# A change to a kernel

A Trainium2 kernel in Tile for eight cores. Each change is traced through the code before it is run; then its result is given, and at the end why.

## The inputs

From the reference program:

~~~python
D_MODEL = 2048
BATCH = 1
SEQ = 256
DEPTH = 1
CHUNK = 64
N_MIXERS = 2
EPS = 1e-6
GLA_HEADS = 4
GLA_KEY_WIDTH = D_MODEL // 2
GLA_VAL_WIDTH = D_MODEL
GLA_DK = GLA_KEY_WIDTH // GLA_HEADS
GLA_DV = GLA_VAL_WIDTH // GLA_HEADS
GLA_GATE_RANK = 16
GLA_GATE_TEMP = 16.0
GLA_IN_WIDTH = 2 * GLA_KEY_WIDTH + 2 * GLA_VAL_WIDTH + GLA_GATE_RANK
S5_WIDTH = D_MODEL // 2
S5_GROUP = 16
S5_GROUPS = S5_WIDTH // S5_GROUP
S5_STATE = 64
S5_DT_MIN = 1e-3
S5_DT_MAX = 1e-1
S5_EIG_CLIP = -1e-4
MLP_HIDDEN = 4 * D_MODEL
kernel_name = "hybrid_gla_s5_stream_block"
~~~

The reference program's inputs, by name, type and shape, before any split over the cores:

~~~text
x: bfloat16 [1, 256, 2048]
gla_norm: bfloat16 [1, 2048]
gla_w_in: bfloat16 [1, 2048, 6160]
gla_w_gate_up: bfloat16 [1, 16, 1024]
gla_b_gate: bfloat16 [1, 1024]
gla_o_norm: bfloat16 [1, 512]
gla_w_out: bfloat16 [1, 2048, 2048]
s5_norm: bfloat16 [0, 2048]
s5_w_in: bfloat16 [0, 2048, 1024]
s5_lam_re: bfloat16 [0, 64, 64]
s5_lam_im: bfloat16 [0, 64, 64]
s5_log_dt: bfloat16 [0, 64]
s5_b_re: bfloat16 [0, 64, 64, 16]
s5_b_im: bfloat16 [0, 64, 64, 16]
s5_c_re: bfloat16 [0, 64, 16, 64]
s5_c_im: bfloat16 [0, 64, 16, 64]
s5_d: bfloat16 [0, 1024]
s5_w_out: bfloat16 [0, 1024, 4096]
mlp_norm: bfloat16 [1, 2048]
mlp_w_up: bfloat16 [1, 2048, 8192]
mlp_w_down: bfloat16 [1, 8192, 2048]
final_norm: bfloat16 [2048]
~~~

## The kernel

This version passes the check below.

~~~python
import concourse.bass as bass
from concourse import mybir
BF = mybir.dt.bfloat16
F32 = mybir.dt.float32
AF = mybir.ActivationFunctionType
ALU = mybir.AluOpType
ET = mybir.EngineType
EIGHT = ("core_a", "core_b", "hbm")
HEAD = ("core_a", "core_b")
EPS = 1e-6
LN16 = 2.772588722239781
D = 2048
NP = 4
W = 256 // NP
def input_shard_spec():
    return {
        "gla_w_gate_up": (None, None, HEAD),
        "gla_b_gate": (None, HEAD),
        "gla_o_norm": (None, "hbm"),
        "gla_w_out": (None, None, EIGHT),
        "mlp_norm": (None, EIGHT),
        "mlp_w_up": (None, None, EIGHT),
        "mlp_w_down": (None, EIGHT, None),
        "final_norm": (EIGHT,),
    }
def kernel(tc, ins, outs):
    nc = tc.nc
    G = [list(range(8))]
    PE, V, A, P, SP = nc.tensor, nc.vector, nc.scalar, nc.gpsimd, nc.sync
    with tc.sbuf_pool(name="sb", bufs=1) as sb, tc.psum_pool(name="ps", bufs=8) as ps:
        def tile(shape, dt, name, bufs=None):
            if bufs is None:
                return sb.tile(shape, dt, name=name)
            return sb.tile(shape, dt, name=name, tag=name.rstrip("0123456789_"), bufs=bufs)
        def bank(name):
            return ps.tile([128, 512], F32, name=name, tag="bank")
        def behind(inst, gate):
            if gate is not None:
                tc.add_manual_dep(
                    inst.ins, gate.ins.name,
                    mybir.DependencyInfo(mybir.DependencyClass.Sync, mybir.DependencyReason.DATA), reason="gate",
                )
        every_z = [tile([128, 8, 129], F32, f"every_z{t}") for t in range(2)]
        every_h = [tile([128, 8, 129], F32, f"every_h{t}") for t in range(2)]
        recv = [[tile([128, 8, W], BF, f"recv{t}_{n}") for n in range(NP)] for t in range(2)]
        every_k = [tile([128, 8, 132], F32, f"every_k{t}") for t in range(2)]
        every_fa = [tile([128, 8, 96], F32, f"every_fa{t}") for t in range(2)]
        every_fb = [tile([128, 8, 36], F32, f"every_fb{t}") for t in range(2)]
        flat = every_k + every_z + every_h + every_fa + every_fb + recv[0] + recv[1]
        with tc.collective(
            replica_groups=G, shared_outs=[x[:] for x in flat], sems=10 + 2 * NP
        ) as cc, tc.manual_schedule():
            sems = list(cc.sems)
            def gather(dst, src, pattern):
                s = sems.pop()
                inc = cc.remote_dma_broadcast_einops(dst[:], src, remote_sem=s, repeat=pattern)
                cc.wait_inc(s, inc, acquire=[dst[:]])
            def scatter(dst, src, pattern):
                s = sems.pop()
                inc = cc.remote_dma_broadcast_einops(dst[:], src, remote_sem=s, rearrange=pattern)
                cc.wait_inc(s, inc, acquire=[dst[:]])
            x_sb = [tile([128, D], BF, f"big{t}", 2) for t in range(2)]
            ws = tile([128, 16, 256], BF, "ws")
            wg = tile([128, 16, 16], BF, "wg")
            wv = tile([128, 16, 256], BF, "wv")
            wr = tile([128, 16, 256], BF, "wr")
            wo = tile([128, 16, 256], BF, "wo")
            wu = tile([128, 16, 1024], BF, "wu")
            wd = tile([128, 8, 2048], BF, "wd")
            gvec = tile([16, 128], BF, "gvec")
            vecs = tile([4, 128], BF, "vecs")
            wgu = tile([17, 256], BF, "wgu")
            fin = tile([128, 256], BF, "fin")
            x = ins["x"]
            A.dma_start(out=gvec[:], in_=ins["gla_norm"][0, :].rearrange("(k p) -> k p", p=128))
            A.preload_act_table_set("natural_log_exp_and_others")
            A.dma_start(out=wgu[0:16, :], in_=ins["gla_w_gate_up"][0])
            A.dma_start(out=wgu[16:17, :], in_=ins["gla_b_gate"][:, :])
            A.dma_start(out=vecs[0:2, :], in_=ins["mlp_norm"][0, :].rearrange("(k p) -> k p", p=128))
            A.dma_start(out=vecs[2:4, :], in_=ins["gla_o_norm"][0, :].rearrange("(k p) -> k p", p=128))
            for i in range(2):
                cs = slice(1024 * i, 1024 * i + 1024)
                SP.dma_start(out=x_sb[0][:, cs], in_=x[0, 0:128, cs])
            win = ins["gla_w_in"][0].rearrange("(k p) c -> p k c", p=128)
            SP.dma_start(out=wg[:], in_=win[:, :, 6144:6160])
            SP.dma_start(out=x_sb[1][:], in_=x[0, 128:256, :])
            pid = SP.partition_id()
            soff = SP.snap((pid // 2) * 256 + ((pid % 2) * (-1024) + 1024))
            voff = SP.snap(pid * 256)
            def load_win(w, off):
                for i in range(2):
                    ks = slice(8 * i, 8 * i + 8)
                    SP.dma_start(out=w[:, ks, :], in_=win[:, ks, bass.ds(off, 256)])
            load_win(ws, soff)
            load_win(wv, voff + 2048)
            load_win(wr, voff + 4096)
            wov = ins["gla_w_out"][0].rearrange("(k p) c -> p k c", p=128)
            def load_wo(i, gate=None):
                ks = slice(8 * i, 8 * i + 8)
                behind(SP.dma_start(out=wo[:, ks, :], in_=wov[:, ks, :]), gate)
            wuv = ins["mlp_w_up"][0].rearrange("(k p) c -> p k c", p=128)
            wdv = ins["mlp_w_down"][0].rearrange("(k p) c -> p k c", p=128)
            def load_wu(c, i, gate=None):
                ks, cs = slice(8 * i, 8 * i + 8), slice(c * 256, c * 256 + 256)
                behind(SP.dma_start(out=wu[:, ks, cs], in_=wuv[:, ks, cs]), gate)
            def load_wd(m, gate=None):
                behind(SP.dma_start(out=wd[:, m, :], in_=wdv[:, m, :]), gate)
            ident = tile([128, 128], BF, "ident")
            ones = tile([128, 512], BF, "ones")
            suf = tile([128, 128], BF, "suf")
            ind = tile([128, 2], BF, "ind")
            eps = tile([128, 1], F32, "eps")
            V.memset(ones[:], 1.0)
            pv = V.partition_id()
            pair = V.snap((pv // 2) * 2)
            odd = V.snap(pv % 2)
            col = V.snap(pv * 256)
            V.memset(eps[:], EPS)
            P.affine_select(out=ident[:], in_=ones[:, 0:128], pattern=[[-1, 128]], compare_op=ALU.is_equal, fill=0.0, base=0, channel_multiplier=1)
            P.affine_select(out=suf[:], in_=ones[:, 0:128], pattern=[[-1, 128]], compare_op=ALU.is_gt, fill=0.0, base=0, channel_multiplier=1)
            P.memset(suf[64:128, 0:64], 0.0)
            P.memset(ind[:], 0.0)
            P.memset(ind[0:64, 0:1], 1.0)
            P.memset(ind[64:128, 1:2], 1.0)
            table = tile([128, 2, 2], F32, "table")
            P.memset(table[:, 0, 0:1], 1.0 / 16.0)
            P.memset(table[:, 0, 1:2], 0.0)
            P.memset(table[:, 1, 0:1], 0.0)
            P.memset(table[:, 1, 1:2], -LN16)
            sel = tile([128, 1, 2], F32, "sel")
            V.tensor_copy(sel[:], table[:, bass.ds(odd, 1), :])
            nh = [0]
            def heat(n):
                nh[0] += 1
                b = bank(f"heat{nh[0]}")
                for i in range(n):
                    PE.matmul(b[:], lhsT=ones[:, 0:128], rhs=ones[:], start=True, stop=True)
            heat(4)
            def rstd(out, ms, power=-0.5, scale=1.0, name="r"):
                l = tile([128, out.shape[1]], F32, f"ln_{name}")
                A.activation(l[:], ms, AF.Ln, bias=eps[:], scale=scale)
                return A.activation(out, l[:], AF.Exp, scale=power)
            def columns(src, n, name):
                b = bank(f"{name}p")
                bb = b[:].bitcast(BF)
                PE.transpose(bb[:, 0:n], src[:], ident[0:n, 0:n])
                o = tile([128, n], F32, name)
                V.tensor_copy(o[:], bb[:, 0:n])
                return o
            gcol = columns(gvec, 16, "gcol")
            xT = [tile([128, 16, 128], BF, f"xT{t}") for t in range(2)]
            rs1, bc = [None] * 2, [None] * 2
            tbs = {}
            def turn(t, hh):
                tb = bank(f"tp{t}{hh}")
                tbv = tb[:].bitcast(BF).rearrange("p (k q) -> p k q", k=8)
                for k in range(8):
                    kk = hh * 8 + k
                    PE.transpose(tbv[:, k, :], x_sb[t][:, kk * 128 : kk * 128 + 128], ident[:])
                tbs[t, hh] = tbv
            def evac(t, a, b):
                hh, n = a // 8, b - a
                V.tensor_tensor(
                    xT[t][:, a:b, :], tbs[t, hh][:, a - 8 * hh : b - 8 * hh, :],
                    gcol[:, a:b].unsqueeze(2).to_broadcast([128, n, 128]), ALU.mult,
                )
            msx = [tile([128, 2], F32, f"msx{t}") for t in range(2)]
            def square(t, i):
                junk = tile([128, 1024], BF, f"junk{t}{i}", 1)
                A.activation(junk[:], x_sb[t][:, 1024 * i : 1024 * i + 1024], AF.Square, scale=float(D) ** -0.5, accum_out=msx[t][:, i : i + 1])
            def stat(t):
                ms = tile([128, 1], F32, f"ms{t}")
                P.tensor_tensor(ms[:], msx[t][:, 0:1], msx[t][:, 1:2], ALU.add)
                rs1[t] = tile([128, 1], F32, f"rs1_{t}")
                rstd(rs1[t][:], ms[:], name=f"x{t}")
            def rows(t):
                hi = tile([128, 128], BF, f"dh{t}")
                lo = tile([128, 128], BF, f"dl{t}")
                V.tensor_scalar(hi[:], ident[:], rs1[t][:], None, ALU.mult)
                V.scalar_tensor_tensor(lo[:], ident[:], rs1[t][:], hi[:], ALU.mult, ALU.subtract)
                b = bank(f"bc{t}")
                PE.matmul(b[:, 0:128], lhsT=ones[:, 0:128], rhs=hi[:], start=True, stop=False)
                PE.matmul(b[:, 0:128], lhsT=ones[:, 0:128], rhs=lo[:], start=False, stop=True)
                bc[t] = tile([128, 128], F32, f"bc{t}")
                A.activation(bc[t][:], b[:, 0:128], AF.Copy)
            def proj(t, w, n, name, b=None, ks=range(16)):
                b = b or bank(name)
                for k in ks:
                    PE.matmul(b[:, 0:n], lhsT=xT[t][:, k, :], rhs=w[:, k, :], start=(k == 0), stop=(k == 15))
                return b
            def projT(t, w, b, j):
                bv = b[:, j * 128 : j * 128 + 128]
                for k in range(16):
                    PE.matmul(bv, lhsT=w[:, k, j * 128 : j * 128 + 128], rhs=xT[t][:, k, :], start=(k == 0), stop=(k == 15))
                return bv
            vS, sT, la = [None] * 2, [None] * 2, [None] * 2
            msgk = [tile([128, 132], F32, f"msgk{t}") for t in range(2)]
            mine, qT, dec, fac = [None] * 2, [None] * 2, [None] * 2, [None] * 2
            def gates1(t):
                b = proj(t, wg, 16, f"pg{t}")
                gl = tile([128, 16], BF, f"gl{t}")
                A.activation(gl[:], b[:, 0:16], AF.Copy, scale=rs1[t][:])
                return gl
            def gates2(t, gl):
                tb = bank(f"glT{t}")
                tbb = tb[:].bitcast(BF)
                PE.transpose(tbb[0:16, 0:128], gl[:], ident[:])
                glT = tile([17, 128], BF, f"glTs{t}")
                P.memset(glT[:], 1.0)
                V.tensor_copy(glT[0:16, :], tbb[0:16, 0:128])
                return glT
            us = {}
            def gates3a(t, glT):
                u = bank(f"u{t}")
                PE.matmul(u[:, 0:256], lhsT=glT[:], rhs=wgu[:], start=True, stop=True)
                us[t] = u
            def gates3b(t):
                u = us[t]
                e = tile([128, 256], F32, f"e{t}")
                A.activation(e[:], u[:, 0:256], AF.Abs)
                A.activation(e[:], e[:], AF.Exp, scale=-1.0)
                A.activation(e[:], e[:], AF.Ln, bias=1.0)
                la[t] = tile([128, 256], BF, f"la{t}")
                V.scalar_tensor_tensor(la[t][:], u[:, 0:256], 0.0, e[:], ALU.min, ALU.subtract)
            def gates4(t):
                s = bank(f"s{t}")
                PE.matmul(s[:, 0:256], lhsT=suf[:], rhs=la[t][:], start=True, stop=True)
                for j in range(2):
                    PE.matmul(s[:, 256 + 2 * j : 258 + 2 * j], lhsT=la[t][:, j * 128 : j * 128 + 128], rhs=ind[:], start=True, stop=True)
                fac[t] = tile([128, 256], F32, f"fac{t}")
                A.activation(fac[t][:], s[:, 0:256], AF.Exp, scale=sel[:, 0, 0:1], bias=sel[:, 0, 1:2])
                A.activation(msgk[t][:, 128:132], s[:, 256:260], AF.Exp, scale=1.0 / 16.0)
            def send_k(t, b):
                last = V.scalar_tensor_tensor(msgk[t][:, 0:128].bitcast(BF), b[:, 0:256], rs1[t][:], fac[t][:], ALU.mult, ALU.mult)
                gather(every_k[t], msgk[t][:], "R p f -> S p R f")
                return last
            def fetch(t):
                mine[t] = tile([128, 2, 256], BF, f"mine{t}")
                V.tensor_copy(mine[t][:], every_k[t][:].bitcast(BF)[:, bass.ds(pair, 2), 0:256])
                dec[t] = tile([128, 1, 4], F32, f"dec{t}")
                V.tensor_copy(dec[t][:], every_k[t][:, bass.ds(pair, 1), 128:132])
                tb = bank(f"qT{t}")
                tbv = tb[:].bitcast(BF)[:, 0:256].rearrange("p (j q) -> p j q", j=2)
                for j in range(2):
                    PE.transpose(tbv[:, j, :], mine[t][:, 1, j * 128 : j * 128 + 128], ident[:])
                qT[t] = tile([128, 2, 128], BF, f"qT{t}")
                A.activation(qT[t][:], tbv, AF.Copy)
            def values(t, b):
                vS[t] = tile([128, 256], BF, f"v{t}")
                A.activation(vS[t][:], b[:, 0:256], AF.Copy, scale=rs1[t][:])
            sh, se = {}, {}
            def silu1(t, bv, j):
                h = tile([128, 128], F32, f"sh{t}{j}")
                e = tile([128, 128], F32, f"se{t}{j}")
                V.tensor_tensor(h[:], bv, bc[t][:], ALU.mult)
                V.tensor_scalar(e[:], h[:], -40.0, None, ALU.max)
                A.activation(e[:], e[:], AF.Exp, scale=-1.0)
                A.activation(e[:], e[:], AF.Ln, bias=1.0)
                A.activation(e[:], e[:], AF.Exp, scale=-1.0)
                sh[t, j], se[t, j] = h, e
            def silu2(t, j):
                if j == 0:
                    sT[t] = tile([128, 2, 128], F32, f"sT{t}")
                V.scalar_tensor_tensor(sT[t][:, j, :], sh[t, j][:], vcol[:, 2 + j : 3 + j], se[t, j][:], ALU.mult, ALU.mult)
            state = [None]
            states = {}
            msgz = [None] * 2
            pbs = {}
            def outer(t):
                for c in range(2):
                    rws = slice(64 * c, 64 * c + 64)
                    pb = bank(f"pb{t}{c}")
                    for j in range(2):
                        PE.matmul(pb[:, j * 256 : j * 256 + 256], lhsT=mine[t][rws, 0, j * 128 : j * 128 + 128], rhs=vS[t][rws, :], start=True, stop=True)
                    pbs[t, c] = pb
            def accumulate(t):
                for c in range(2):
                    pb = pbs[t, c]
                    S = tile([128, 2, 256], BF, f"S{t}{c}")
                    for j in range(2):
                        if state[0] is None:
                            V.tensor_copy(S[:, j, :], pb[:, j * 256 : j * 256 + 256])
                        else:
                            V.scalar_tensor_tensor(
                                S[:, j, :], state[0][:, j, :], dec[t][:, 0, 2 * j + c : 2 * j + c + 1],
                                pb[:, j * 256 : j * 256 + 256], ALU.mult, ALU.add,
                            )
                    state[0] = S
                    states[t, c] = S
            def gla(t):
                oT = bank(f"oT{t}")
                oTv = oT[:, 0:256].rearrange("p (j q) -> p j q", j=2)
                for c in range(2):
                    rws = slice(64 * c, 64 * c + 64)
                    for jj in range(2):
                        for j in range(2):
                            PE.matmul(
                                oTv[:, jj, rws], lhsT=states[t, c][:, j, jj * 128 : jj * 128 + 128], rhs=qT[t][:, j, rws],
                                start=(j == 0), stop=(j == 1),
                            )
                msgz[t] = tile([128, 129], F32, f"msgz{t}")
                o2 = tile([128, 2, 128], BF, f"o2{t}")
                A.activation(o2[:], oTv, AF.Square)
                sp = bank(f"sp{t}")
                for j in range(2):
                    PE.matmul(sp[:, 0:1], lhsT=o2[:, j, :], rhs=ones[:, 0:1], start=(j == 0), stop=(j == 1))
                A.activation(msgz[t][:, 128:129], sp[:, 0:1], AF.Copy)
                return oTv
            def send_z(t, oTv):
                for j in range(2):
                    last = V.tensor_tensor(msgz[t][:, j * 64 : j * 64 + 64].bitcast(BF), oTv[:, j, :], sT[t][:, j, :], ALU.mult)
                gather(every_z[t], msgz[t][:], "R p f -> S p R f")
                return last
            h1 = [None] * 2
            hb = [None] * 2
            msgh = [None] * 2
            def wout(t):
                ez = every_z[t][:].bitcast(BF)
                szv = every_z[t][:, :, 128:129].rearrange("p (h two) o -> p h (two o)", two=2)
                ssh = tile([128, 4], F32, f"ssh{t}")
                V.tensor_tensor(ssh[:], szv[:, :, 0], szv[:, :, 1], ALU.add)
                rh = tile([128, 4], F32, f"rh{t}")
                rstd(rh[:], ssh[:], scale=1.0 / 512.0, name=f"z{t}")
                acc = tile([128, 256], F32, f"h1_{t}")
                hb[t] = tile([128, 256], BF, f"hb{t}")
                msgh[t] = tile([128, 129], F32, f"msgh{t}")
                for h in range(4):
                    b = bank(f"wo{t}{h}")
                    for k in range(4):
                        r, j = 2 * h + k // 2, k % 2
                        PE.matmul(
                            b[:, 0:256], lhsT=ez[:, r, j * 128 : j * 128 + 128], rhs=wo[:, r * 2 + j, :],
                            start=(k == 0), stop=(k == 3),
                        )
                    if h == 3:
                        V.scalar_tensor_tensor(hb[t][:], b[:, 0:256], rh[:, h : h + 1], acc[:], ALU.mult, ALU.add)
                        h1[t] = tile([128, 256], F32, f"h1f_{t}")
                        V.scalar_tensor_tensor(h1[t][:], b[:, 0:256], rh[:, h : h + 1], acc[:], ALU.mult, ALU.add)
                    else:
                        V.scalar_tensor_tensor(
                            acc[:], b[:, 0:256], rh[:, h : h + 1],
                            x_sb[t][:, bass.ds(col, 256)] if h == 0 else acc[:], ALU.mult, ALU.add,
                        )
                j1 = tile([128, 256], BF, f"jj{t}", 1)
                A.activation(j1[:], hb[t][:], AF.Square, scale=float(D) ** -0.5, accum_out=msgh[t][:, 128:129])
            def send_h(t):
                tb = bank(f"hT{t}")
                tbv = tb[:].bitcast(BF)[:, 0:256].rearrange("p (j q) -> p j q", j=2)
                for j in range(2):
                    PE.transpose(tbv[:, j, :], hb[t][:, j * 128 : j * 128 + 128], ident[:])
                V.tensor_scalar(msgh[t][:, 0:64].bitcast(BF), tbv[:, 0, :], vcol[:, 0:1], None, ALU.mult)
                last = A.activation(msgh[t][:, 64:128].bitcast(BF), tbv[:, 1, :], AF.Copy, scale=vcol[:, 1:2])
                gather(every_h[t], msgh[t][:], "R p f -> S p R f")
                return last
            aT = tile([128, 8, 256], BF, "aT")
            rsq = [None] * 2
            def up_scale(t):
                ss = tile([128, 1], F32, f"ss2_{t}")
                V.reduce_sum(ss[:], every_h[t][:, :, 128], axis=mybir.AxisListType.X)
                r = tile([128, 1], F32, f"rsq{t}")
                rstd(r[:], ss[:], power=-1.0, name=f"h{t}")
                rsq[t] = r
            def up(t, ms):
                eh = every_h[t][:].bitcast(BF)
                for m in ms:
                    b = bank(f"up{t}{m}")
                    for k in range(16):
                        PE.matmul(
                            b[:, 0:128], lhsT=wu[:, k, m * 128 : m * 128 + 128],
                            rhs=eh[:, k // 2, (k % 2) * 128 : (k % 2) * 128 + 128], start=(k == 0), stop=(k == 15),
                        )
                    rl = tile([128, 128], F32, f"rl{t}{m}", 4)
                    A.activation(rl[:], b[:, 0:128], AF.Relu)
                    V.tensor_tensor(aT[:, m, t * 128 : t * 128 + 128], b[:, 0:128], rl[:], ALU.mult)
            wdv4 = wd[:].rearrange("p m (s n c) -> p m s n c", s=8, n=NP)
            def down_mm(t, b, n, m):
                PE.matmul(
                    b[:].rearrange("p (s c) -> p s c", s=8), lhsT=aT[:, m, t * 128 : t * 128 + 128],
                    rhs=wdv4[:, m, :, n, :], start=(m == 0), stop=(m == 7),
                )
            def down_send(t, b, n):
                y = tile([128, 8 * W], BF, f"y{t}{n}", 5)
                A.activation(y[:, 0 : 4 * W], b[:, 0 : 4 * W], AF.Copy, scale=rsq[t][:])
                V.tensor_scalar(y[:, 4 * W :], b[:, 4 * W :], rsq[t][:], None, ALU.mult)
                scatter(recv[t][n], y[:], "R p (S c) -> S p R c")
            msgfa = [tile([128, 96], F32, f"msgfa{t}") for t in range(2)]
            msgfb = [tile([128, 36], F32, f"msgfb{t}") for t in range(2)]
            h2 = [tile([128, 256], F32, f"h2_{t}") for t in range(2)]
            def piece(t, n, s):
                cs = slice(n * W, n * W + W)
                V.tensor_tensor(h2[t][:, cs], s, h1[t][:, cs], ALU.add)
                j2 = tile([128, W], BF, f"jk{t}{n}", 2)
                A.activation(j2[:], h2[t][:, cs], AF.Square, scale=float(D) ** -0.5, accum_out=msgfb[t][:, 32 + n : 33 + n])
                dst = msgfa[t][:, 32 * n : 32 * n + 32] if n < 3 else msgfb[t][:, 0:32]
                V.tensor_tensor(dst.bitcast(BF), h2[t][:, cs], fin[:, cs], ALU.mult)
                if n == 2:
                    gather(every_fa[t], msgfa[t][:], "R p f -> S p R f")
                if n == 3:
                    gather(every_fb[t], msgfb[t][:], "R p f -> S p R f")
            def sum_pe(t, n):
                b = bank(f"fs{t}{n}")
                for r in range(8):
                    PE.matmul(b[:, 0:W], lhsT=ident[:], rhs=recv[t][n][:, r, :], start=(r == 0), stop=(r == 7))
                piece(t, n, b[:, 0:W])
            def sum_v(t, n):
                s = tile([128, W], F32, f"rs{t}{n}", 2)
                V.reduce_sum(s[:], recv[t][n][:].rearrange("p r c -> p c r"), axis=mybir.AxisListType.X)
                piece(t, n, s[:])
            def last(t):
                tot = tile([128, 1], F32, f"tot{t}")
                V.reduce_sum(tot[:], every_fb[t][:, :, 32:36], axis=mybir.AxisListType.XY)
                r = tile([128, 1], F32, f"rs3_{t}")
                rstd(r[:], tot[:], name=f"f{t}")
                o = tile([128, D], BF, f"big{2 + t}", 2)[:].rearrange("p (r f) -> p r f", r=8)
                ea = every_fa[t][:].bitcast(BF)
                eb = every_fb[t][:].bitcast(BF)
                for i in range(4):
                    rr = slice(2 * i, 2 * i + 2)
                    if i % 2 == 0:
                        V.tensor_scalar(o[:, rr, 0:192], ea[:, rr, :], r[:], None, ALU.mult)
                        V.tensor_scalar(o[:, rr, 192:256], eb[:, rr, 0:64], r[:], None, ALU.mult)
                    else:
                        A.activation(o[:, rr, 0:192], ea[:, rr, :], AF.Copy, scale=r[:])
                        A.activation(o[:, rr, 192:256], eb[:, rr, 0:64], AF.Copy, scale=r[:])
                    SP.dma_start(
                        out=outs[0][0, t * 128 : t * 128 + 128, 512 * i : 512 * i + 512].rearrange("p (r f) -> p r f", r=2),
                        in_=o[:, rr, :],
                    )
            def front(t, rb):
                silu1(t, projT(t, wr, rb, 0), 0)
                fetch(t)
                outer(t)
                accumulate(t)
                silu2(t, 0)
                silu1(t, projT(t, wr, rb, 1), 1)
                o = gla(t)
                silu2(t, 1)
                return send_z(t, o)
            square(0, 0)
            turn(0, 0)
            evac(0, 0, 8)
            square(0, 1)
            turn(0, 1)
            stat(0)
            evac(0, 8, 16)
            heat(2)
            gl0 = gates1(0)
            turn(1, 0)
            glT0 = gates2(0, gl0)
            turn(1, 1)
            square(1, 0)
            gates3a(0, glT0)
            evac(1, 0, 8)
            evac(1, 8, 12)
            gates3b(0)
            b0 = proj(0, ws, 256, "ps0", None, range(8))
            square(1, 1)
            gates4(0)
            proj(0, ws, 256, "ps0", b0, range(8, 16))
            evac(1, 12, 16)
            k0 = send_k(0, b0)
            load_wo(0, k0)
            stat(1)
            gl1 = gates1(1)
            b1 = proj(1, ws, 256, "ps1", None, range(8))
            rows(0)
            glT1 = gates2(1, gl1)
            proj(1, ws, 256, "ps1", b1, range(8, 16))
            gates3a(1, glT1)
            gates3b(1)
            vcol = columns(vecs, 4, "vcol")
            v0 = proj(0, wv, 256, "pv0")
            values(0, v0)
            gates4(1)
            k1 = send_k(1, b1)
            load_wo(1, k1)
            z0 = front(0, bank("pr0"))
            load_wu(0, 0, z0)
            values(1, proj(1, wv, 256, "pv1"))
            rows(1)
            z1 = front(1, bank("pr1"))
            wout(0)
            hh0 = send_h(0)
            load_wu(0, 1, z1)
            wout(1)
            load_wu(1, 0, hh0)
            up_scale(0)
            up(0, (0,))
            hh1 = send_h(1)
            load_wu(1, 1, hh1)
            for c in range(2, 4):
                for i in range(2):
                    load_wu(c, i)
            SP.dma_start(out=fin[:], in_=ins["final_norm"][:].partition_broadcast(128))
            for m in range(8):
                load_wd(m)
            up(0, (1, 2, 3))
            up_scale(1)
            up(1, (0, 1))
            up(0, (4, 5))
            up(1, (2, 3))
            up(0, (6, 7))
            up(1, (4, 5, 6, 7))
            bs = [bank(f"dn0{n}") for n in range(NP)]
            for m in range(8):
                for n in range(NP):
                    down_mm(0, bs[n], n, m)
            for n in range(NP):
                down_send(0, bs[n], n)
            for n in range(NP):
                b = bank(f"dn1{n}")
                for m in range(8):
                    down_mm(1, b, n, m)
                down_send(1, b, n)
                if n == 0:
                    sum_v(0, 0)
                    sum_v(0, 1)
                if n == 1:
                    sum_v(0, 2)
                    sum_v(0, 3)
                    sum_pe(1, 0)
                if n == 2:
                    last(0)
                    sum_pe(1, 1)
            for n in range(2, 4):
                sum_pe(1, n)
            last(1)
~~~

## The check

Each version is built for the chip and then run in the instruction-level simulator with its race detector on. The run must end, and the outputs must be finite and agree with the reference within bounds. A version can fail by a data race, a semaphore race, a deadlock, NaN or inf, wrong values, a read of memory that it has not written, or a refusal by the build. The simulator fills memory that was never written with NaN and refuses most reads of bytes that still belong to an earlier tile. Tile gives a tile its slot at its first write; tiles of one tag take their slots in the order in which the code first writes them, while other ready work may be reordered; a deadlock over slots is found when the kernel is built.

## Change 1, to the kernel above

~~~diff
--- before.py
+++ after.py
@@ -1,5 +1,7 @@
 import concourse.bass as bass
 from concourse import mybir
+from concourse.kernels.custom_comms.operand import DstId, remote_transfer
+from concourse.replica_groups import PhysicalAddress, get_dma_mask_from_physical, logical_to_physical_core_id
 BF = mybir.dt.bfloat16
 F32 = mybir.dt.float32
 AF = mybir.ActivationFunctionType
@@ -43,10 +45,10 @@
         every_z = [tile([128, 8, 129], F32, f"every_z{t}") for t in range(2)]
         every_h = [tile([128, 8, 129], F32, f"every_h{t}") for t in range(2)]
         recv = [[tile([128, 8, W], BF, f"recv{t}_{n}") for n in range(NP)] for t in range(2)]
-        every_k = [tile([128, 8, 132], F32, f"every_k{t}") for t in range(2)]
+        peer = [tile([128, 256], BF, f"peer{t}") for t in range(2)]
         every_fa = [tile([128, 8, 96], F32, f"every_fa{t}") for t in range(2)]
         every_fb = [tile([128, 8, 36], F32, f"every_fb{t}") for t in range(2)]
-        flat = every_k + every_z + every_h + every_fa + every_fb + recv[0] + recv[1]
+        flat = peer + every_z + every_h + every_fa + every_fb + recv[0] + recv[1]
         with tc.collective(
             replica_groups=G, shared_outs=[x[:] for x in flat], sems=10 + 2 * NP
         ) as cc, tc.manual_schedule():
@@ -112,8 +114,8 @@
             eps = tile([128, 1], F32, "eps")
             V.memset(ones[:], 1.0)
             pv = V.partition_id()
-            pair = V.snap((pv // 2) * 2)
             odd = V.snap(pv % 2)
+            even = V.snap(1 - pv % 2)
             col = V.snap(pv * 256)
             V.memset(eps[:], EPS)
             P.affine_select(out=ident[:], in_=ones[:, 0:128], pattern=[[-1, 128]], compare_op=ALU.is_equal, fill=0.0, base=0, channel_multiplier=1)
@@ -170,7 +172,7 @@
                 A.activation(junk[:], x_sb[t][:, 1024 * i : 1024 * i + 1024], AF.Square, scale=float(D) ** -0.5, accum_out=msx[t][:, i : i + 1])
             def stat(t):
                 ms = tile([128, 1], F32, f"ms{t}")
-                P.tensor_tensor(ms[:], msx[t][:, 0:1], msx[t][:, 1:2], ALU.add)
+                (V if t else P).tensor_tensor(ms[:], msx[t][:, 0:1], msx[t][:, 1:2], ALU.add)
                 rs1[t] = tile([128, 1], F32, f"rs1_{t}")
                 rstd(rs1[t][:], ms[:], name=f"x{t}")
             def rows(t):
@@ -194,8 +196,12 @@
                     PE.matmul(bv, lhsT=w[:, k, j * 128 : j * 128 + 128], rhs=xT[t][:, k, :], start=(k == 0), stop=(k == 15))
                 return bv
             vS, sT, la = [None] * 2, [None] * 2, [None] * 2
-            msgk = [tile([128, 132], F32, f"msgk{t}") for t in range(2)]
-            mine, qT, dec, fac = [None] * 2, [None] * 2, [None] * 2, [None] * 2
+            msgk = [tile([128, 256], BF, f"msgk{t}") for t in range(2)]
+            pair_cols = [tile([128, 2, 256], BF, f"pair{t}") for t in range(2)]
+            qT, dec, fac = [None] * 2, [None] * 2, [None] * 2
+            glTs = [tile([17, 128], BF, f"glTs{t}") for t in range(2)]
+            for t in range(2):
+                P.memset(glTs[t][:], 1.0)
             def gates1(t):
                 b = proj(t, wg, 16, f"pg{t}")
                 gl = tile([128, 16], BF, f"gl{t}")
@@ -205,8 +211,7 @@
                 tb = bank(f"glT{t}")
                 tbb = tb[:].bitcast(BF)
                 PE.transpose(tbb[0:16, 0:128], gl[:], ident[:])
-                glT = tile([17, 128], BF, f"glTs{t}")
-                P.memset(glT[:], 1.0)
+                glT = glTs[t]
                 V.tensor_copy(glT[0:16, :], tbb[0:16, 0:128])
                 return glT
             us = {}
@@ -229,20 +234,35 @@
                     PE.matmul(s[:, 256 + 2 * j : 258 + 2 * j], lhsT=la[t][:, j * 128 : j * 128 + 128], rhs=ind[:], start=True, stop=True)
                 fac[t] = tile([128, 256], F32, f"fac{t}")
                 A.activation(fac[t][:], s[:, 0:256], AF.Exp, scale=sel[:, 0, 0:1], bias=sel[:, 0, 1:2])
-                A.activation(msgk[t][:, 128:132], s[:, 256:260], AF.Exp, scale=1.0 / 16.0)
+                dec[t] = tile([128, 4], F32, f"dec{t}")
+                A.activation(dec[t][:], s[:, 256:260], AF.Exp, scale=1.0 / 16.0)
             def send_k(t, b):
-                last = V.scalar_tensor_tensor(msgk[t][:, 0:128].bitcast(BF), b[:, 0:256], rs1[t][:], fac[t][:], ALU.mult, ALU.mult)
-                gather(every_k[t], msgk[t][:], "R p f -> S p R f")
+                last = V.scalar_tensor_tensor(msgk[t][:], b[:, 0:256], rs1[t][:], fac[t][:], ALU.mult, ALU.mult)
+                V.tensor_copy(pair_cols[t][:, bass.ds(odd, 1), :], msgk[t][:].unsqueeze(1))
                 return last
+            def swap():
+                sem = [sems.pop(), sems.pop()]
+                for arm in tc.SwitchCoreId([ET.Pool], n=128):
+                    here = arm.pa.phys
+                    there = logical_to_physical_core_id(arm.logical ^ 1, arm.node_id_4, trn_type="TRN2")
+                    pa = PhysicalAddress.from_phys(there)
+                    mask = get_dma_mask_from_physical(here, there)
+                    engines = [e for e in range(16) if mask >> e & 1][:8]
+                    for t in range(2):
+                        cc.remote_dma_fused([
+                            remote_transfer(
+                                dst_ids=[DstId(rid=pa.rid, pnc=pa.pnc)], dma_engine_mask=sum(1 << e for e in engines),
+                                remote_sem=sem[t].sem, src=msgk[t][:], dst=peer[t][:],
+                            )
+                        ])
+                for t in range(2):
+                    cc.wait_inc(sem[t], 8, acquire=[peer[t][:]])
             def fetch(t):
-                mine[t] = tile([128, 2, 256], BF, f"mine{t}")
-                V.tensor_copy(mine[t][:], every_k[t][:].bitcast(BF)[:, bass.ds(pair, 2), 0:256])
-                dec[t] = tile([128, 1, 4], F32, f"dec{t}")
-                V.tensor_copy(dec[t][:], every_k[t][:, bass.ds(pair, 1), 128:132])
+                V.tensor_copy(pair_cols[t][:, bass.ds(even, 1), :], peer[t][:].unsqueeze(1))
                 tb = bank(f"qT{t}")
                 tbv = tb[:].bitcast(BF)[:, 0:256].rearrange("p (j q) -> p j q", j=2)
                 for j in range(2):
-                    PE.transpose(tbv[:, j, :], mine[t][:, 1, j * 128 : j * 128 + 128], ident[:])
+                    PE.transpose(tbv[:, j, :], pair_cols[t][:, 1, j * 128 : j * 128 + 128], ident[:])
                 qT[t] = tile([128, 2, 128], BF, f"qT{t}")
                 A.activation(qT[t][:], tbv, AF.Copy)
             def values(t, b):
@@ -271,7 +291,7 @@
                     rws = slice(64 * c, 64 * c + 64)
                     pb = bank(f"pb{t}{c}")
                     for j in range(2):
-                        PE.matmul(pb[:, j * 256 : j * 256 + 256], lhsT=mine[t][rws, 0, j * 128 : j * 128 + 128], rhs=vS[t][rws, :], start=True, stop=True)
+                        PE.matmul(pb[:, j * 256 : j * 256 + 256], lhsT=pair_cols[t][rws, 0, j * 128 : j * 128 + 128], rhs=vS[t][rws, :], start=True, stop=True)
                     pbs[t, c] = pb
             def accumulate(t):
                 for c in range(2):
@@ -282,7 +302,7 @@
                             V.tensor_copy(S[:, j, :], pb[:, j * 256 : j * 256 + 256])
                         else:
                             V.scalar_tensor_tensor(
-                                S[:, j, :], state[0][:, j, :], dec[t][:, 0, 2 * j + c : 2 * j + c + 1],
+                                S[:, j, :], state[0][:, j, :], dec[t][:, 2 * j + c : 2 * j + c + 1],
                                 pb[:, j * 256 : j * 256 + 256], ALU.mult, ALU.add,
                             )
                     state[0] = S
@@ -428,9 +448,6 @@
                     )
             def front(t, rb):
                 silu1(t, projT(t, wr, rb, 0), 0)
-                fetch(t)
-                outer(t)
-                accumulate(t)
                 silu2(t, 0)
                 silu1(t, projT(t, wr, rb, 1), 1)
                 o = gla(t)
@@ -458,43 +475,58 @@
             gates4(0)
             proj(0, ws, 256, "ps0", b0, range(8, 16))
             evac(1, 12, 16)
-            k0 = send_k(0, b0)
-            load_wo(0, k0)
             stat(1)
             gl1 = gates1(1)
+            send_k(0, b0)
             b1 = proj(1, ws, 256, "ps1", None, range(8))
-            rows(0)
             glT1 = gates2(1, gl1)
             proj(1, ws, 256, "ps1", b1, range(8, 16))
             gates3a(1, glT1)
             gates3b(1)
+            rows(0)
+            v0 = proj(0, wv, 256, "pv0", None, range(8))
+            gates4(1)
+            proj(0, wv, 256, "pv0", v0, range(8, 16))
+            k1 = send_k(1, b1)
+            swap()
+            load_wo(0)
+            load_wo(1)
+            values(0, v0)
+            fetch(0)
+            outer(0)
+            accumulate(0)
             vcol = columns(vecs, 4, "vcol")
-            v0 = proj(0, wv, 256, "pv0")
-            values(0, v0)
-            gates4(1)
-            k1 = send_k(1, b1)
-            load_wo(1, k1)
             z0 = front(0, bank("pr0"))
             load_wu(0, 0, z0)
             values(1, proj(1, wv, 256, "pv1"))
             rows(1)
-            z1 = front(1, bank("pr1"))
+            fetch(1)
+            outer(1)
+            accumulate(1)
+            rb = bank("pr1")
+            silu1(1, projT(1, wr, rb, 0), 0)
+            silu2(1, 0)
             wout(0)
+            silu1(1, projT(1, wr, rb, 1), 1)
             hh0 = send_h(0)
-            load_wu(0, 1, z1)
-            wout(1)
+            o1 = gla(1)
+            silu2(1, 1)
+            z1 = send_z(1, o1)
+            load_wu(0, 1, z0)
             load_wu(1, 0, hh0)
             up_scale(0)
-            up(0, (0,))
+            up(0, (0, 1))
+            wout(1)
+            up(0, (2,))
             hh1 = send_h(1)
-            load_wu(1, 1, hh1)
+            up(0, (3,))
+            load_wu(1, 1, z1)
             for c in range(2, 4):
                 for i in range(2):
-                    load_wu(c, i)
+                    load_wu(c, i, hh1)
             SP.dma_start(out=fin[:], in_=ins["final_norm"][:].partition_broadcast(128))
             for m in range(8):
                 load_wd(m)
-            up(0, (1, 2, 3))
             up_scale(1)
             up(1, (0, 1))
             up(0, (4, 5))
~~~

### Trace

**Step 1. Hunks in order.**
1. Two imports for remote-transfer helpers and core-id mapping.
2. `every_k` (two tiles, [128, 8, 132] F32) becomes `peer` (two tiles, [128, 256] BF) and `flat` follows.
3. `pair` goes and `even = V.snap(1 - pv % 2)` comes.
4. `stat(1)` adds on V instead of P.
5. `msgk` becomes BF [128, 256]. `pair_cols` and early-memset `glTs` are new, and `mine` goes.
6. `gates2` uses `glTs[t]`.
7. `dec[t]` is [128, 4], computed locally. `send_k` copies into `pair_cols` instead of gathering.
8. New `swap()` takes two semaphores, sends per core and waits for 8. `fetch` copies `peer` into the other half.
9. `outer` and `accumulate` use the new names and index.
10. `front` loses fetch, outer and accumulate.
11. The main sequence is reordered: `swap`, ungated `load_wo`, core 1's front written out, `up(0, ...)` split up, `load_wu` gates and positions changed.

**Step 2. Which half goes where.** Does `pair_cols` match `mine`? `soff` gives an even pid offset (pid//2)*256 + 1024, the keys, and an odd pid (pid//2)*256 + 0, the queries. `mine[:, 0]` was the even core, hence keys, and `mine[:, 1]` held the queries. Core 0 has odd=0 and even=1: its own keys go to index 0 and the peer's queries to index 1. Core 5 has odd=1 and even=0: its own queries go to index 1 and the peer's keys to index 0. `outer` reads index 0 and the transpose in `fetch` reads index 1. Both halves are written first, by `send_k` and `fetch`. The layout agrees.

**Step 3. Decay.** Formerly `dec` came from the even core's message; now each core uses its own. `gla_w_gate_up` and `gla_b_gate` are sharded over `HEAD`, four ways, so each core holds 256 gate columns. With `hbm` the last axis of `EIGHT`, both cores of a pair hold the same ones. `s[:, 256:260]` is scaled by 1/16 without `sel`, so it does not depend on parity. The index `2 * j + c` reaches 3 on a width of 4. The values are the same.

**Step 4. Semaphores.** There are 10 + 8 = 18. Users are swap 2, z 2, h 2, fa 2, fb 2 and recv 8, which makes 18. Each swap semaphore has one sender, the partner. The mask is cut to eight engines by `[:8]` and the wait is for 8. The Trainium skill says participating engines each post +1 for an ordinary DMA; how `remote_dma_fused` counts, and whether the mask has eight bits, is not printed. Nothing visible disagrees.

**Step 5. Sources of the swap.** `src=msgk[t][:]` is written by V in `send_k(0, b0)` and `send_k(1, b1)`, both ahead of `swap()`. `msgk` is not written again. `peer[t]` is read in `fetch(t)`, after `cc.wait_inc(sem[t], 8, acquire=[peer[t][:]])`. That access is ordered.

**Step 6. The ones row.** `glTs` is memset to 1.0 on all 17 rows before `gates2` overwrites rows 0 to 15, so row 16 is 1.0 when `gates3a` reads it. Operands are SBUF for P and PSUM to SBUF for V. Legal.

**Step 7. PSUM banks.** Eight slots share tag `bank`. `pr1` stays open longest: after it come wo00, wo01, wo02, wo03, hT0, oT1 and sp1, seven banks, and up00 is the eighth. The last reader of `pr1` is `silu1(1, projT(1, wr, rb, 1), 1)`, before hT0, so its slot can come free. `pv0` is followed by `s1`, then read by `values(0, v0)` before `qT0`. `ps1` is followed by glT1, u1, bc0, pv0 and s1 before `send_k(1, b1)` reads it. No cycle shows.

**Step 8. Who writes `wu` before each `up`?** `load_wu(c, i)` writes k in 8i..8i+7 and columns 256c..256c+255. `up(t, ms)` for m reads k = 0..15 at columns 128m..128m+127, so m = 0, 1 need c = 0 and m = 2, 3 need c = 1, both values of i. The new order is:
- `load_wu(0, 0, z0)`: k 0..7, columns 0..255.
- `load_wu(0, 1, z0)`: k 8..15, columns 0..255.
- `load_wu(1, 0, hh0)`: k 0..7, columns 256..511.
- `up(0, (0, 1))`: columns 0..255, k 0..15, all written.
- `wout(1)`
- `up(0, (2,))`: columns 256..383, k 0..15.
- `hh1 = send_h(1)`
- `up(0, (3,))`: columns 384..511, k 0..15.
- `load_wu(1, 1, z1)`: k 8..15, columns 256..511.

For m = 2, trip k = 0 reads `wu[:, 0, 256:384]`, written; k = 7 is written; k = 8 reads `wu[:, 8, 256:384]`. Is there an earlier writer of those bytes? The only lines writing `wu` are inside `load_wu`, and the only call with c = 1, i = 1 is the one below `up(0, (3,))`. The old text had only `up(0, (0,))` ahead of it, and `up(0, (1, 2, 3))` came after all the loads.

Could ordering rescue it? Dependencies are recorded from traced accesses. Here the read is traced first, so the later DMA becomes a write-after-read that must follow the matmul. The gate `z1` only delays the DMA further. The matmul for k = 8 to 15 therefore reads bytes of `wu` that no instruction has filled. `wu` is a single tile already live from `load_wu(0, 0, z0)`, so the slot exists, but this part holds the never-written fill.

**Step 9. Remaining places.** For c = 2, 3, `load_wu(c, i, hh1)` precedes `up(0, (4, 5))`, and `hh1` is issued before it, so the SP queue makes no cycle. `load_wo(0)` and `load_wo(1)` precede `wout(0)`. `vcol` is made before `front(0, ...)` uses it. `states[1, c]` comes from `accumulate(1)` before `gla(1)`, and `sT[1]` is complete before `send_z(1, o1)`.

**Step 10. Weighing.** The swap closes on the visible lines apart from helper behaviour that is not printed. Step 8 is certain on every schedule: the m = 2 group's upper eight k slices are read before their only load. The forecast is a read of never-written SBUF at the `up02` matmul; if the run went on, NaN from the fill would spread through `aT` to the output, but the read comes first.

Verdict before the run: it reads memory that it has not written, or goes out of bounds (chance of passing: 3 in 100).

### Result

The version read memory that it had not written, or went out of bounds.

~~~text
concourse.bass_interp.WorkerFailure: Worker process crashed during simulation: 1 (exit code 1), 2 (exit code 1), 3 (exit code 1), 4 (exit code 1), 5 (exit code 1), 6 (exit code 1), 7 (exit code 1), 8 (exit code 1)
Worker 1 raised RuntimeError: Attempt to read data for sbuf tensor wu_130 (id: 31) accessed memory that's uninitialized
(The other workers' errors are in this exception's `raised`, and on stderr.)
~~~

## Trying a fix

Step 8 found this fault. Worker 1's uninitialized read of `wu_130` (id 31) fits it: `up(0, (2,))` needs `load_wu(1, 1, z1)`, traced only after `up(0, (3,))`. The load has to precede that first reader; `z1` already exists there, so its gate can stay.

~~~diff
--- before.py
+++ after.py
@@ -515,4 +515,5 @@
             load_wu(0, 1, z0)
             load_wu(1, 0, hh0)
+            load_wu(1, 1, z1)
             up_scale(0)
             up(0, (0, 1))
@@ -521,5 +522,4 @@
             hh1 = send_h(1)
             up(0, (3,))
-            load_wu(1, 1, z1)
             for c in range(2, 4):
                 for i in range(2):
~~~

All sixteen k slices of columns 256 to 511 are now written before m = 2 and 3 read them. The gate `z1` comes from `send_z(1, o1)`, which needs no part of `wu`, so the SP queue gains no cycle. No tile or semaphore is added. The remaining risk is a fault hidden by the early stop; the simulation got past the build, which favours a pass. Chance of passing: 88 in 100.

The patched version passed the check.

The run confirms that the moved load closes the read, and with it the forecast of no queue cycle. It shows nothing of a chip, where the patched version was not run. The patch cures the fault: the write now precedes its first reader, and the gate `z1` stays. It gives up only the load's late place below three `up` calls. Directly above `up(0, (2,))` would serve by the code, untested.

## Why change 1 failed

The deciding rule is Tile's: it takes dependencies from the order of the traced accesses, and a gate can add a wait but cannot turn a later write into an earlier one. The first kernel was protected by its order, with `up(0, (1, 2, 3))` below all the loads.

A chip (not run) would be harmed too: those matmuls would multiply by whatever bytes lay in SBUF, and the late load could not mend `aT`.

The trace in hindsight. Step 8 decided it, by listing the loads against the `up` calls.

Two side remarks are false, and neither touches the verdict. Step 1, item 11, speaks of "core 1's front", but the index 1 of `front(1, ...)` is the second 128-row tile (`t = 1`), which every core runs. Step 7 says that `pr1` stays open longest, but only four banks, wo00 to wo03, are opened between its first write and its last read, while step 7's own list gives `ps1` five; its finding of no cycle stands. The recounts of steps 3 and 4 hold: `dec` index 3 on a width of 4, and 18 semaphores.

Step 4 left open how `remote_dma_fused` counts and whether the mask has eight bits, neither being printed. The patched version keeps `swap()` unchanged, with the wait for 8, so the simulator accepts it. The trace named no second fault, and the passing run showed none.

To carry over. When a reordering moves consumers of a tile that is loaded in blocks ahead of some of its loads, list for each consumer the row and column blocks that it reads, and check that each block's load stands earlier in the code; a gate on a later load cannot make it earlier.
